# A change to a kernel

A Trainium2 kernel in raw Bass. Each change is traced through the code before it is run; then its result is given, and at the end why.

## The inputs

From the reference program:

~~~python
D_MODEL = 1024
BATCH = 1
SEQ = 256
DEPTH = 2
DEC_BATCH = 8
DEC_SEQ = 1
PAST_LEN = 2048
PAGE_SIZE = 128
N_EVEN = (DEPTH + 1) // 2
N_ODD = DEPTH // 2
MIX_A = D_MODEL // 2
MIX_B = D_MODEL - MIX_A
HG_HEAD_DIM = 128
HG_HEADS = MIX_A // HG_HEAD_DIM
GDN_HEAD_DIM = 128
GDN_HEADS = MIX_B // GDN_HEAD_DIM
GDN_CONV = 4
POOL_WINDOWS = (2, 4, 8, 16)
POOL_GROUPS = len(POOL_WINDOWS)
POOL_GROUP_DIM = D_MODEL // POOL_GROUPS
POOL_BUF = max(POOL_WINDOWS) - 1
D_FF = ((8 * D_MODEL // 3 + 127) // 128) * 128
IN_EVEN = 4 * MIX_A + 4 * MIX_B + 2 * GDN_HEADS
HG_CHUNK = 32
GDN_CHUNK = 64
EPS = 1e-6
kernel_name = 'hybrid_hgrn2_gdn_pool_decoder_step'
~~~

The reference program's inputs, by name, type and shape:

~~~text
x_prompt: float32 [1, 256, 1024]
x_sample: float32 [8, 1, 1024]
state_hgrn: float32 [1, 8, 4, 128, 128]
state_gdn: float32 [1, 8, 4, 128, 128]
state_gdn_conv: float32 [1, 8, 3, 1536]
state_pool: float32 [1, 8, 15, 1024]
hgrn_lb: float32 [1, 512]
w_in_even: float32 [1, 1024, 4104]
hgrn_norm_w: float32 [1, 128]
gdn_conv_w: float32 [1, 4, 1536]
gdn_a_log: float32 [1, 4]
gdn_dt_bias: float32 [1, 4]
gdn_norm_w: float32 [1, 128]
w_out_even: float32 [1, 1024, 1024]
pool_w_in: float32 [1, 1024, 1024]
pool_w_group: float32 [1, 4, 256, 256]
pool_scale: float32 [1, 1024]
norm_ffn1: float32 [2, 1024]
ffn1_w_gate: float32 [2, 1024, 2816]
ffn1_w_up: float32 [2, 1024, 2816]
ffn1_w_down: float32 [2, 2816, 1024]
norm_mix: float32 [2, 1024]
norm_ffn2: float32 [2, 1024]
ffn2_w_gate: float32 [2, 1024, 2816]
ffn2_w_up: float32 [2, 1024, 2816]
ffn2_w_down: float32 [2, 2816, 1024]
final_norm: float32 [1024]
~~~

## The kernel

This version passes the check below. Parts that the changes do not touch are left out, as marked.

~~~python
from contextlib import ExitStack
import numpy as np
import concourse.bass as bass
from concourse import mybir
F32 = mybir.dt.float32
F32R = mybir.dt.float32r
BF16 = mybir.dt.bfloat16
U16 = mybir.dt.uint16
ALU = mybir.AluOpType
ACT = mybir.ActivationFunctionType
P = 128
EPS = 1e-6
PROMPT, NSAMP = 256, 8
TOK = PROMPT + NSAMP
CH = PROMPT // P
# ... lines 16 to 19 left out
HEADS, DH = 4, 128
# ... lines 21 to 27 left out
LEVELS = 7
# ... lines 29 to 48 left out
def build(nc, A, O_):
# ... lines 50 to 56 left out
    with ctx:
# ... lines 58 to 67 left out
        ident = sb("ident", [P, P])
# ... lines 69 to 72 left out
        lvl = sb("lvl", [P, 2 * LEVELS + 1, P], BF16)
# ... lines 74 to 85 left out
        with ExitStack() as ffn_space:
            padding("a_hi_start", 8, ffn_space)
            a_hi = sb("a_hi", [P, KF, ROW], F32R, ffn_space)[:, :, 0:TOK]
            padding("a_lo_start", 0, ffn_space)
            a_lo = sb("a_lo", [P, KF, ROW], F32R, ffn_space)[:, :, 0:TOK]
            sg = sb("sg", [P, 2, TOK], on=ffn_space)
            pr = sb("pr", [P, 2, TOK], on=ffn_space)
        XH = sb("XH", [P, KD * TOK])
        XL = sb("XL", [P, KD * TOK])
        HS1, HS2 = XL[:, 0:512], XL[:, 512:1024]
        PT = sb("PT", [P, 32, TOK])
        C = sb("C", [P, CT, TOK])
        O = sb("O", [P, KD, TOK])
        DEC = sb("DEC", [P, 8, P])
        AT = sb("AT", [P, 8, P])
        qscale = sb("qscale", [P, 1])
# ... lines 102 to 126 left out
        PTf = PT[:, :, :].rearrange("p a b -> p (a b)")
        QP, KS = PTf[:, 16 * TOK:16 * TOK + 1024], PTf[:, 16 * TOK + 1024:16 * TOK + 2048]
        ATT = PTf[:, 16 * TOK + 2048:16 * TOK + 3072].rearrange("p (i n) -> p i n", n=P)
        hnf = hn[:, :, :].rearrange("p a b -> p (a b)")
        QG, TOTS = hnf[:, 0:1024], hnf[:, 1024:2048]
        HVT = PTf[:, 0:1024].rearrange("p (i n) -> p i n", n=P)
        HKT = PTf[:, 1024:2048].rearrange("p (i n) -> p i n", n=P)
        GG = sb("GG", [P, 4, TOK])
# ... lines 135 to 142 left out
        def total(l):
            off = sum(1024 >> (m + 1) for m in range(l))
            return TOTS[:, off:off + (512 >> l)]
# ... lines 146 to 148 left out
        KVH = sb("KVH", [P, 2, 32], F32R)
# ... lines 150 to 159 left out
        ps = ctx.enter_context(nc.psum_tensor("ps", [P, 8, 512], F32))
        psA = ps[:, 4:6, :].rearrange("p b (i n) -> p (b i) n", n=P)
        psC = ps[:, 0:2, :].rearrange("p b (i n) -> p (b i) n", n=P)
# ... lines 163 to 166 left out
        (hi_done, lo_done, used, silu_done, prod_done, ahi_done, alo_done, res_done,
         x_done, sq_done, ss_done, root_done, rstd_done, xwhi_done, xwlo_done,
         gate_done, sg_done, p_ready, const_done,
         pooled, dve_chain, act_chain, pool_chain) = [sem(n) for n in (
             "hi_done", "lo_done", "used", "silu_done", "prod_done", "ahi_done",
             "alo_done", "res_done", "x_done", "sq_done", "ss_done", "root_done", "rstd_done",
             "xwhi_done", "xwlo_done", "gate_done", "sg_done", "p_ready", "const_done", "pooled", "dve_chain",
             "act_chain", "pool_chain")]
        stage_sem = {}
        def st(name):
            if name not in stage_sem:
                stage_sem[name] = sem(name)
            return stage_sem[name]
        PROW = VN[:, 0:2, :].rearrange("p i n -> p (i n)")[:, 0:KD * 23]
        block = ctx.enter_context(nc.Block())
        rstd2 = rstd[:, :].unsqueeze(1).broadcast_to([P, 2, TOK])
        def group_w(half):
            return (DEC, AT)[half][:, :, :].rearrange("p a b -> p (a b)").rearrange("p (a n) -> p a n", n=256)
# ... lines 185 to 206 left out
        def span(c):
            return slice(2 * P - 1, P - 1, -1) if c else slice(0, P)
        def tiles(a, l, side):
            return a.rearrange("p h (j two r) -> p h j two r", two=2, r=1 << l)[:, :, :, side, :]
        turned = [(slice(0, P), slice(0, P)), (slice(P, PROMPT), span(1)), (slice(PROMPT, TOK), slice(PROMPT, TOK))]
# ... lines 212 to 215 left out
        def both(a, step, l, mixed=False):
            h = 1 << l
            dims = [[step, 2], [2 * h, a.shape[1] // (2 * h)], [1, h]]
            if mixed:
                dims[0], dims[1] = dims[1], dims[0]
            return bass.AP(a.tensor, a.offset, [list(a.ap[0])] + dims)
        @block.sync
        def _(sp):
# ... lines 224 to 262 left out
            for n, b in enumerate(PROJ):
                for half in range(2):
                    load(S_PROJ + 2 * n + half, half_block(w_in[0], b, half))
            for q, (n, half) in enumerate(WO):
                load(S_WOUT + q, half_block(w_out[0], n, half))
# ... lines 268 to 272 left out
            for c, half in ((0, 0), (0, 1), (1, 0)):
                sp.wait_ge(st(f"y_ok{half}"), c + 1)
                sp.dma_start(y_prompt[0, c * P:(c + 1) * P, half * 512:(half + 1) * 512],
                             PTf[:, c * D + half * 512:c * D + half * 512 + 512]).then_inc(st("y_out"), 16)
# ... lines 277 to 279 left out
        def even_scalar(act, tick, link, norm, root):
            A = nc.scalar
            def slots(lo, hi):
                for q in range(lo, hi):
                    tick(S_PROJ + q)
            def tap0(c0):
                act.wait_ge(p_ready, c0 // 2 + 2 if c0 == 8 else (2 if c0 == 4 else 4))
                for c in range(c0, c0 + 4):
                    w = C_CONV + (CONV - 1) * CT + c
                    ins = A.activation(conv_acc(c), PT[:, 16 + c, 0:PROMPT], ACT.Identity, scale=par[:, w:w + 1])
# ... lines 290 to 296 left out
            A.activation(GB[:, 6, :], GB[:, 7, :], ACT.Sigmoid).then_inc(st("gate_act"), 1)
            link(A.activation(GB[:, 1, :], GB[:, 0, :], ACT.Abs))
            link(A.activation(GB[:, 3, :], GB[:, 1, :], ACT.Exp, scale=-1.0))
# ... lines 300 to 307 left out
            for g in range(2):
                for c in range(CH):
                    A.activation(C[:, 4 * g:4 * g + 4, c * P:(c + 1) * P], conv_sums(g, c), ACT.Silu)
            A.activation(C[:, 0:8, PROMPT:TOK], C[:, 0:8, PROMPT:TOK], ACT.Silu).then_inc(st("conv_silu"), 1)
            slots(14, 15)
            act.wait_ge(st("tok_T"), 1)
            A.copy(SMALL[:, 0:32], ps[:, 6, 0:32]).then_inc(st("gb_tok"), 1)
# ... lines 315 to 319 left out
            A.copy(SMALL[:, 128:160], ps[:, 7, 32:64]).then_inc(st("bs"), 1)
# ... lines 321 to 326 left out
            A.activation(SMALL[:, 48:56], SMALL[:, 40:48], ACT.Exp, scale=-1.0).then_inc(st("ebt"), 1)
# ... lines 328 to 333 left out
            for c in range(CH):
                A.activation(C[:, 8:12, c * P:(c + 1) * P], conv_sums(2, c), ACT.Silu)
            A.activation(C[:, 8:12, PROMPT:TOK], C[:, 8:12, PROMPT:TOK], ACT.Silu).then_inc(st("conv_silu"), 1)
            def decay_state(j):
                act.wait_ge(st(f"samp_in{j if j < 6 else j - 6}"), 16 if j < 6 else 32)
                h = j % 4
                for b in range(NSAMP):
                    col = SMALL[:, 96 + 8 * h + b:97 + 8 * h + b] if j < 4 else GG[:, h, PROMPT + b:PROMPT + b + 1]
                    ins = A.activation(SV(j)[:, b, :], SV(j)[:, b, :], ACT.Identity, scale=col)
# ... lines 343 to 346 left out
                slots(22 + j, 23 + j)
            act.wait_ge(p_ready, 10)
# ... lines 349 to 365 stand in the diff
            act.wait_ge(st("samp_read"), 1)
            A.copy(READS, ps[:, 6, :]).then_inc(st("read_rows"), 1)
# ... lines 368 to 370 left out
            A.copy(HVT, psD).then_inc(st("tiles_copied"), 1)
            act.wait_ge(st("samp_vn"), 1)
            A.copy(KVH[:, 0, :].rearrange("p (h b) -> p h b", h=4), C[:, 4:8, PROMPT:TOK])
            A.copy(KVH[:, 1, :], WV[:, 0, :]).then_inc(st("kv_hi"), 1)
            slots(31, 32)
            act.wait_ge(st("kv_T"), 1)
            for h in range(HEADS):
                ins = A.activation(KM[:, h, :], ps[0:96, 6, 256:384], ACT.Identity, scale=headm[:, h:h + 1])
            ins.then_inc(st("km"), 1)
            gates = [lambda: A.activation(PT[:, 12:16, :], PT[:, 12:16, :], ACT.Sigmoid),
                     lambda: A.activation(PT[:, 28:32, :], PT[:, 28:32, :], ACT.Silu).then_inc(st("gates"), 1)]
            def read_rows(y):
                act.wait_ge(st("samp_read"), y + 2)
                A.copy(HREADS[y], ps[:, 7, 0:128]).then_inc(st("read_rows"), 1)
            for l in range(1, LEVELS):
                act.wait_ge(st("inv_x"), l)
                if l == 1:
                    act.wait_ge(st("inv"), 1)
                A.copy(X, psX).then_inc(st("inv_xc"), 1)
                if l > 1:
                    act.wait_ge(st("inv_u"), l - 1)
                    for side, bank in ((0, psV), (1, psT)):
                        if l < LEVELS - 1:
                            ins = A.copy(tiles(UP, l, side), tiles(bank, l, side))
                        else:
                            ins = A.copy(U[:, 4 * side:4 * side + 4, :], bank)
                    ins.then_inc(st("inv"), 1)
                if l == 3:
                    act.wait_ge(p_ready, 16)
                    gates[0]()
                if l == 1:
                    act.wait_ge(st("kv3"), 1)
                    A.copy(KVH[:, 0, :], SMALL[:, 192:224])
                    A.copy(KVH[:, 1, :].rearrange("p (h b) -> p h b", h=4), PT[:, 8:12, PROMPT:TOK])\
                        .then_inc(st("kv_hi"), 1)
                if l == LEVELS - 1:
                    gates[1]()
                    read_rows(1)
                    act.wait_ge(st("gates"), 1)
                    A.activation(PT[:, 12:16, :], PT[:, 12:16, :], ACT.Identity, scale=par[:, C_HGN:C_HGN + 1])
                    A.activation(PT[:, 28:32, :], PT[:, 28:32, :], ACT.Identity, scale=par[:, C_GDN:C_GDN + 1])\
                        .then_inc(st("gates"), 1)
                if l in READ:
                    decay_state(READ[l])
                if l == 4:
                    read_rows(0)
            act.wait_ge(st("s1_mm"), 1)
            A.copy(S1[:, :, :], psA[:, 0:4, :]).then_inc(st("s1"), 1)
            act.wait_ge(st("tiles_T"), 5)
            A.copy(HKT, psC).then_inc(st("tiles_copied"), 1)
            act.wait_ge(st("hs_mm"), 1)
            A.copy(HS1, ps[:, 2, :]).then_inc(st("hs1"), 1)
# ... lines 423 to 425 left out
            A.activation(hn[:, 0:4, 0:PROMPT], psC.rearrange("p (h c) t -> p h (c t)", h=4), ACT.Square)
# ... lines 427 to 430 left out
            A.activation(RN[:, 0:HALF], ps[:, 2, 0:HALF], ACT.Sqrt, bias=eps[:, 0:1], scale=1.0 / DH).then_inc(st("norm_root"), 1)
            samples_stored(act, (4, 5))
            def round_o(tiles):
                for k in tiles:
                    act.wait_ge(st("o_norm"), k + 1)
                    A.copy(x_hi[:, k, :], O[:, k, :]).then_inc(st("o_hi"), 1)
            round_o(range(2))
            act.wait_ge(st("o_mm"), 1)
            for c in range(CH):
# ... lines 440 to 443 left out
            A.activation(RN2[:, 0:HALF], ps[:, 6, 0:HALF], ACT.Sqrt, bias=eps[:, 0:1], scale=1.0 / DH).then_inc(st("norm_root"), 1)
# ... lines 445 to 463 left out
        def _(act):
            chain = [0]
            def link(ins):
                chain[0] += 1
                ins.then_inc(act_chain, 1)
                act.wait_ge(act_chain, chain[0])
            def tick(s, i=None):
# ... lines 471 to 476 left out
                nc.scalar.copy(w_hi[:, w % SPL, :], raw[:, w % RAW, :]).then_inc(hi_done, 1)
# ... lines 478 to 481 left out
            def scaled(n, d):
                out = parts(n)[0][:, d, :] if n < 6 else XH[:, d * TOK:(d + 1) * TOK]
                nc.scalar.activation(out, x[:, d, :], ACT.Identity,
                                     scale=par[:, 8 * n + d:8 * n + d + 1]).then_inc(xwhi_done, 1)
            def norm(n, tiles=range(KD)):
                if tiles[0] == 0:
                    nc.scalar.activation(seed[:, :], eps[:, 0:1], ACT.Sqrt)
                for z in tiles:
# ... lines 490 to 500 left out
            def ffn(n):
                s0, b0 = S_FFN[n], NB * n
                def silu(b, i=None):
# ... lines 504 to 506 left out
                    nc.scalar.activation(sg[:, :, :], pr[:, :, :], ACT.Silu).then_inc(silu_done, 1)
                def round_a(b, i=None):
                    act.wait_ge(prod_done, v(b + 1, i, 2))
                    f = 2 * (b - b0) if i is None else i * 4 + 2 * (b - b0)
                    nc.scalar.copy(a_hi[:, bass.ds(f, 2), :], pr[:, :, :]).then_inc(ahi_done, 1)
# ... lines 512 to 556 left out
            def quarter(s, y):
                nc.scalar.copy(w_hi[:, s, y * BLK:(y + 1) * BLK], raw[:, s, y * BLK:(y + 1) * BLK])\
# ... lines 559 to 596 left out
            for c in range(CH):
                act.wait_ge(st("y_T"), 2 * c + 1)
                nc.scalar.activation(PTf[:, c * D:c * D + 512], ps[:, 2 + 2 * c, :], ACT.Identity,
                                     scale=rinv[:, c:c + 1]).then_inc(st("y_ok0"), 1)
# ... lines 601 to 604 left out
        def even_vector(dve, tick, link, residual, weighted, root_inverse):
# ... lines 606 to 611 left out
            def slots(lo, hi):
                for q in range(lo, hi):
# ... lines 614 to 616 left out
            def tap(c0, j):
                back = CONV - 1 - j
                for c in range(c0, c0 + 4):
                    w = C_CONV + j * CT + c
                    acc = conv_acc(c)[:, back:PROMPT]
                    ins = V.scalar_tensor_tensor(acc, PT[:, 16 + c, 0:PROMPT - back], par[:, w:w + 1], acc, ALU.mult,
                                                 ALU.add)
                return ins
# ... lines 625 to 632 stand in the diff
            dve.wait_ge(st("ab_in"), 48)
            V.tensor_tensor(WAB[:, :, 0:8], WAB[:, :, 0:8], par[:, 8:16].unsqueeze(2).broadcast_to([P, KD, 8]), ALU.mult)\
                .then_inc(st("wab"), 1)
# ... lines 636 to 644 left out
            for to, tok in turned:
                ins = V.tensor_copy(GB[:, 7, to], ps[0:8, 7, tok])
# ... lines 647 to 668 left out
            dve.wait_ge(p_ready, 6)
            def wall(j):
                return par[:, C_CONV + j * CT:C_CONV + (j + 1) * CT].unsqueeze(2).broadcast_to([P, CT, NSAMP])
# ... lines 672 to 674 left out
            link(V.tensor_tensor(cs, PT[:, 16:28, PROMPT:TOK], wall(CONV - 1), ALU.mult))
# ... lines 676 to 684 left out
            for y in range(2):
                ins = V.tensor_tensor(SMALL[0:8, 256 + 32 * y:288 + 32 * y].rearrange("p (h b) -> p h b", h=4),
                                      GB[:, 5 + y, PROMPT:TOK].unsqueeze(1).broadcast_to([8, 4, NSAMP]),
                                      ident[0:8, 4 * y:4 * y + 4].unsqueeze(2).broadcast_to([8, 4, NSAMP]), ALU.mult)
# ... lines 689 to 726 left out
            def by_chunk(a):
                return a[:, :, :].rearrange("p (c h) n -> p c h n", c=CH)
            def masks(a):
                return a[:, :, :].unsqueeze(2).broadcast_to([P, CH, 4, P])
# ... lines 731 to 748 left out
            smp = slice(PROMPT, TOK)
# ... lines 750 to 764 left out
            def kv_parts(y, keys, values):
# ... lines 766 to 768 left out
                hi = KVH[:, :, :].bitcast(F32)
                k3, v3 = KV3[:, 0], KV3[:, 1]
                V.tensor_copy(k3[:, 0:2, :], hi[:, 0, :].unsqueeze(1).broadcast_to([P, 2, 32]))
                V.tensor_copy(v3[:, 0:3:2, :], hi[:, 1, :].unsqueeze(1).broadcast_to([P, 2, 32]))
                V.tensor_tensor(hb(k3[:, 2, :]), keys, hb(hi[:, 0, :]), ALU.subtract)
                V.tensor_tensor(hb(v3[:, 1, :]), values, hb(hi[:, 1, :]), ALU.subtract).then_inc(st("kv3"), 1)
            def kv_rows(y):
# ... lines 776 to 778 left out
                if y:
                    V.tensor_tensor(KM[:, :, :], ps[0:96, 7, 256:384].unsqueeze(1).broadcast_to([96, HEADS, P]),
                                    headm[:, :].unsqueeze(2).broadcast_to([96, HEADS, P]), ALU.mult)
                V.tensor_tensor(VM[:, :, :], ps[0:96, 7, 384:512].unsqueeze(1).broadcast_to([96, NSAMP, P]),
                                diagm[:, :].unsqueeze(2).broadcast_to([96, NSAMP, P]), ALU.mult)\
                    .then_inc(st("kv_rows"), 1)
            idb = ident[:, :].unsqueeze(1).broadcast_to([P, 8, P])
            def mask(m, n=4):
                return lvl[:, m, :].bitcast(U16).unsqueeze(1).broadcast_to([P, n, P])
            def halves(m, l, side, n=4):
                return half_cols(lvl[:, m, :].bitcast(U16), l, side).unsqueeze(1).broadcast_to([P, n, P >> (l + 1), 1 << l])
            def parts_of(bank, l):
                v = bank.rearrange("p h (c j r) -> p h c j r", c=CH, r=1 << l)
                return v[:, :, 0], v[:, :, 1]
            def merge(a, l, bank):
                c0, c1 = parts_of(bank, l)
# ... lines 795 to 803 stand in the diff
            link(V.tensor_copy(UP, idb[:, 0:4, :]))
            slots(27, 28)
            dve.wait_ge(st("gdn_in"), 1)
            for side, m in ((0, LEVELS), (1, 0)):
                ins = V.copy_predicated(tiles(UP, 1, side), halves(m, 1, side), tiles(AT[:, 0:4, :], 1, side))
# ... lines 809 to 811 left out
            V.copy_predicated(T[:, 4:8, :], mask(LEVELS), psX)
            V.copy_predicated(T[:, 0:4, :], mask(0), psX).then_inc(st("inv_tc"), 1)
            slots(29, 30)
# ... lines 815 to 823 stand in the diff
                for bh in range(2):
                    ins = V.tensor_copy(HQ4[:, :, z, bh, :, 2 * z + bh], hq[:, :, z, bh, :])
# ... lines 826 to 833 left out
            V.memset(ATT[:, :, :], 0.0).then_inc(st("hg_merge"), 1)
            dve.wait_ge(st("read_T"), 1)
            V.tensor_copy(hbb(hb(rdq)), rd[:, :, :, :, 0])
# ... lines 837 to 857 stand in the diff
                dve.wait_ge(st("samp_dec"), j + 1)
                dve.wait_ge(st("samp_outer"), j + 1)
                V.tensor_tensor(SV(j), SV(j), psD, ALU.add).then_inc(st("samp_new"), 1)
            kv_rows(0)
# ... lines 862 to 867 stand in the diff
                elif r == LEVELS - 1:
                    dve.wait_ge(st("inv"), r)
                    V.copy_predicated(tiles(U[:, 4:8, :], r, 1), halves(r, r, 1), tiles(psT, r, 1))
                    V.copy_predicated(tiles(U[:, 0:4, :], r, 0), halves(LEVELS + r, r, 0), tiles(psT, r, 0))\
                        .then_inc(st("inv"), 1)
                if r == LEVELS:
                    dve.wait_ge(st("tiles_T"), 4)
                    read_columns(1)
                    V.tensor_tensor(KT[:, :, :], psA, SMALL[:, 80:88].unsqueeze(2).broadcast_to([P, 8, P]), ALU.mult)\
                        .then_inc(st("kt"), 1)
                    dve.wait_ge(st("vn_mm"), 1)
                    V.tensor_tensor(VN[:, 0:4, :], psB[:, 0:4, :], beta[:, 0:4].unsqueeze(2).broadcast_to([P, 4, P]),
                                    ALU.mult).then_inc(st("vn"), 1)
                dve.wait_ge(st("hg_att"), r + 1)
                if r == 0:
# ... lines 883 to 891 stand in the diff
                new_state(r)
                if r == 1:
                    kv_parts(1, hb(SMALL[:, 192:224]), PT[:, 8:12, smp])
# ... lines 895 to 902 left out
            dve.wait_ge(st("qk4"), 4)
            V.tensor_tensor(WV[:, 2, :], ps[:, 7, 128:160], vn, ALU.mult)
# ... lines 905 to 911 stand in the diff
            link(V.tensor_tensor(VN[:, 4:8, :], psA[:, 4:8, :],
                                 SMALL[:, 52:56].unsqueeze(2).broadcast_to([P, 4, P]), ALU.mult))
            V.tensor_tensor(VT[:, 4:8, :], VT[:, 4:8, :], VN[:, 4:8, :], ALU.subtract).then_inc(st("rhs1"), 1)
            dve.wait_ge(st("s1"), 1)
            V.tensor_tensor(S2[:, :, :], S1[:, :, :], SMALL[:, 68:72].unsqueeze(2).broadcast_to([P, 4, P]), ALU.mult)
            dve.wait_ge(st("hs1"), 1)
            dve.wait_ge(st("hg_tot"), 1)
            link(V.tensor_tensor(hs2v, hs1v, totc, ALU.mult))
            dve.wait_ge(st("vn_mm"), 2)
            dve.wait_ge(st("rhs1"), 1)
            V.tensor_tensor(VN[:, 4:8, :], psB[:, 0:4, :], beta[:, 4:8].unsqueeze(2).broadcast_to([P, 4, P]), ALU.mult)\
                .then_inc(st("vn"), 1)
            dve.wait_ge(st("hs_mm"), 2)
            V.tensor_tensor(HS2, HS2, ps[:, 3, :], ALU.add).then_inc(st("hs2"), 1)
            dve.wait_ge(st("gates"), 2)
            dve.wait_ge(st("norm_sq"), 2)
            V.tensor_tensor(O[:, 0:4, 0:PROMPT], psC.rearrange("p (h c) t -> p h (c t)", h=4),
                            PT[:, 12:16, 0:PROMPT], ALU.mult)
            V.tensor_tensor(O[:, 0:4, smp], O[:, 0:4, smp], PT[:, 12:16, smp], ALU.mult).then_inc(st("o_gated"), 1)
# ... lines 931 to 956 left out
            for c in range(CH):
                V.tensor_tensor(O[:, 4:8, c * P:(c + 1) * P], psA[:, 4 * c:4 * c + 4, :], PT[:, 28:32, c * P:(c + 1) * P],
                                ALU.mult)
            V.tensor_tensor(O[:, 4:8, smp], O[:, 4:8, smp], PT[:, 28:32, smp], ALU.mult).then_inc(st("o_gated"), 1)
# ... lines 961 to 982 left out
        def odd_vector(dve, tick, link, residual, root_inverse):
# ... lines 984 to 994 left out
            V.tensor_tensor(SMALL[:, 64:128].rearrange("p (g n) -> p g n", g=4), ps[:, 1, 0:64].rearrange("p (g n) -> p g n", g=4),
                            cnt[:, :, 15:16].broadcast_to([P, 4, 16]), ALU.mult).then_inc(st("hist_sums"), 1)
            end = PAD + PROMPT
            for m, gi in enumerate(GROUPS):
                pair, w = slice(2 * gi, 2 * gi + 2), WINDOWS[gi]
                dve.wait_ge(used, S_PIN + 2 * m + 2)
                z = (2 * m + 2) % 8
                V.tensor_tensor(up[:, pair, PAD:], ps[:, z:z + 2, 0:TOK], rstd2, ALU.mult).then_inc(st("pool_u"), 1)
# ... lines 1003 to 1006 left out
                for step in range(gi + 1):
                    back = 1 << step
                    lo = 2 * back - 1
# ... lines 1010 to 1032 left out
        def _(dve):
            chain = [0]
            def link(ins):
                chain[0] += 1
                ins.then_inc(dve_chain, 1)
                dve.wait_ge(dve_chain, chain[0])
# ... lines 1039 to 1056 left out
            def weighted(n, z):
                dve.wait_ge(xwhi_done, 8 * n + z + 1)
                d = tile_of(n, z)
                hi, lo = parts(n)
# ... lines 1061 to 1067 left out
            def ffn(n):
# ... lines 1069 to 1076 left out
                def factor(b, i=None):
                    dve.wait_ge(silu_done, v(b + 1, i, 2))
                    nc.vector.tensor_tensor(sg[:, :, :], sg[:, :, :], rstd2, ALU.mult).then_inc(sg_done, 1)
# ... lines 1080 to 1194 left out
            nc.vector.tensor_tensor(PTf[:, 2 * D:2 * D + KD * NSAMP].rearrange("p (k b) -> p k b", k=KD),
                                    XH[:, :].rearrange("p (k t) -> p k t", k=KD)[:, :, PROMPT:TOK],
                                    rsam[:, :].unsqueeze(1).broadcast_to([P, KD, NSAMP]), ALU.mult).then_inc(st("y_ok1"), 1)
        def even_tensor(pe, mm, three, blk_slot, first_slots, xw_slot):
            tr = nc.tensor.transpose
# ... lines 1200 to 1202 left out
            def slots(lo, hi):
                for q in range(lo, hi):
# ... lines 1205 to 1207 left out
                    elif n >= 2 and q % 2 == 0:
                        pe.wait_ge(p_ready, n - 1)
# ... lines 1210 to 1256 left out
            for y, t0 in ((0, 4), (1, 0)):
                if y:
                    pe.wait_ge(st("qk_n"), 1)
                for h in range(4):
                    rows = slice(32 * h, 32 * h + 32)
                    for i in range(2):
                        one = 32 * h + 4 * t0 + 8 * i
                        ins = mm(ps[:, 4 + h, i * HALF:(i + 1) * HALF], ident[rows, one:one + 1].broadcast_to([32, P]),
# ... lines 1265 to 1279 left out
            for i, (c, h) in enumerate(ch):
                ins = tr(psB[:, i, :], C[:, 8 + h, c * P:(c + 1) * P], ident[:, :])
# ... lines 1282 to 1284 left out
            for i in range(8):
                ins = tr(psA[:, i, :], AT[:, i, :], ident[:, :])
# ... lines 1287 to 1291 left out
            def kv_rows(y):
# ... lines 1293 to 1295 left out
                for z in range(2):
                    ins = tr(ps[0:96, 7 if y or z else 6, 256 + 128 * z:384 + 128 * z], KV3[:, z].rearrange("p a b -> p (a b)"),
                             ident[:, :])
# ... lines 1299 to 1313 left out
            for h in range(4):
                ins = tr(ps[:, 6, h * P:(h + 1) * P], READS[:, h * P:(h + 1) * P], ident[:, :])
            ins.then_inc(st("read_T"), 1)
            slots(30, 31)
            pe.wait_ge(p_ready, 15)
            for i, (h, c) in enumerate(hc):
                ins = tr(psD[:, i, :], PT[:, 8 + h, c * P:(c + 1) * P], ident[:, :])
# ... lines 1321 to 1323 left out
            def read_back(y):
                pe.wait_ge(st("read_rows"), y + 2)
                tr(ps[:, 7, 256 + y * P:256 + (y + 1) * P], HREADS[y], ident[:, :]).then_inc(st("read_T"), 1)
            for r in range(LEVELS + 1):
                inverse = 1 <= r < LEVELS
                if r == 1:
                    pe.wait_ge(p_ready, 16)
                if inverse:
                    pe.wait_ge(st("inv_tc"), r)
                    for h in range(4):
                        ins = mm(psX[:, h, :], AT[:, h, :], both(T[:, 4 + h, :], (1 << r) - 512, r), start=True, stop=True)
                    ins.then_inc(st("inv_x"), 1)
                if 2 <= r < LEVELS:
                    for c, bank in ((1, psV), (0, psT)):
                        for h in range(4):
                            ins = tr(bank[:, h, :], T[:, 4 * (1 - c) + h, :], ident[:, :])
                    ins.then_inc(st("inv_u"), 1)
                if r == LEVELS:
                    pe.wait_ge(st("inv"), LEVELS)
                    for i, (c, h) in enumerate(ch):
                        ins = tr(psA[:, i, :], C[:, 4 + h, c * P:(c + 1) * P], ident[:, :])
# ... lines 1345 to 1348 left out
                    ins.then_inc(st("vn_mm"), 1)
                if r == 0:
                    pe.wait_ge(st("hg_q"), 1)
                    pe.wait_ge(st("tiles_copied"), 2)
                else:
                    pe.wait_ge(st("hg_merge"), r + 1)
# ... lines 1355 to 1365 stand in the diff
                    for h in range(4):
                        if r < LEVELS - 1:
                            ins = mm(psT[:, h, :], UP[:, h, :], X[:, h, :], start=True, stop=True)
                        else:
# ... lines 1370 to 1376 stand in the diff
                    key_query(1)
                    kv_rows(1)
# ... lines 1379 to 1400 left out
                ins = mm(psA[:, h, :], KT[:, h, :], VN[:, h, :], start=True, stop=True)
            ins.then_inc(st("s1_mm"), 1)
# ... lines 1403 to 1409 stand in the diff
                ins = mm(psA[:, 4 + h, :], C[:, 4 + h, P:2 * P], S1[:, h, :], start=True, stop=True)
            ins.then_inc(st("s1_mm"), 1)
            pe.wait_ge(st("tiles_copied"), 3)
            pe.wait_ge(st("samp_new"), 8)
            for y in range(2):
                for h in range(4):
                    ins = mm(ps[:, 2 + y, h * P:(h + 1) * P], HKT[:, 2 * h + y, :], HVT[:, 2 * h + y, :], start=True,
# ... lines 1417 to 1420 left out
                ins = mm(psB[:, h, :], U[:, h, :], VT[:, 4 + h, :], start=True, stop=True)
            ins.then_inc(st("vn_mm"), 1)
# ... lines 1423 to 1432 stand in the diff
                for i in range(2):
                    for h in range(4):
# ... lines 1435 to 1437 left out
            def factors(y, f):
                pe.wait_ge(st("norm_r"), y + 2)
                for h in range(4):
                    rows = slice(32 * h, 32 * h + 32)
                    for i in range(2):
                        row = 32 * h + 8 * i
                        ins = mm(ps[:, 4 * y + h, i * HALF:(i + 1) * HALF], ident[rows, row:row + 1].broadcast_to([32, P]),
# ... lines 1445 to 1463 left out
            for q, (n, half) in enumerate(WO):
# ... lines 1465 to 1468 left out
                for k4 in range(4):
                    k = 4 * half + k4
                    if (q, k4) == (0, 1):
                        mean_squares(1, 6)
                    if (q, k4) == (1, 2):
# ... lines 1474 to 1477 left out
                    for j in range(2):
                        ins = three(ps[:, 2 * n + j, 0:TOK], s, k4 * BLK + j * P, x_hi[:, k, :], x_lo[:, k, :],
                                    k == 0, k == KD - 1)
                ins.then_inc(used, 1)
        def odd_tensor(pe, mm, three, first_slots, xw_slot):
            tr = nc.tensor.transpose
# ... lines 1484 to 1509 left out
        def _(pe):
            mm = nc.tensor.matmul
            def three(out, s, c0, hi, lo, first, last):
                wh = w_hi[:, s % SPL, c0:c0 + P]
                wl = w_lo[:, s % SPL, c0:c0 + P]
                out, hi, lo = out[:, ::-1], hi[:, ::-1], lo[:, ::-1]
                mm(out, wh, hi, start=first, stop=False)
                mm(out, wh, lo, start=False, stop=False)
                return mm(out, wl, hi, start=False, stop=last)
            def blk_slot(s, half, banks, i=None, k_wait=None, hi=x_hi, lo=x_lo, order=range(KD)):
# ... lines 1520 to 1651 left out
        def _(pool):
            G = nc.gpsimd
            n_chain = [0]
            def link(ins):
                n_chain[0] += 1
                ins.then_inc(pool_chain, 1)
                pool.wait_ge(pool_chain, n_chain[0])
            link(G.memset(ident[:, :], 0.0))
            G.affine_select(out=ident[:, :], in_=ident[:, :], compare_op=ALU.not_equal, fill=1.0, base=0,
# ... lines 1661 to 1684 left out
            G.memset(lvl[:, 0:2 * LEVELS, :], 0.0)
            link(G.tensor_copy(lvl[:, 2 * LEVELS, :], ident[:, :]))
            for l in range(LEVELS):
# ... lines 1688 to 1690 left out
                for m, side, lo, hi in ((l, 1, 0, h - 1), (LEVELS + l, 0, h, 2 * h - 1)):
                    part = lvl[:, m, :].rearrange("p (j two r) -> p j two r", two=2, r=h)[:, :, side, :]
                    link(G.memset(part, 1.0))
                    link(G.affine_select(out=part, in_=part, compare_op=ALU.is_ge, fill=0.0, base=-lo,
                                         pattern=pat, channel_multiplier=1))
                    link(G.affine_select(out=part, in_=part, compare_op=ALU.is_ge, fill=0.0, base=hi,
                                         pattern=neg, channel_multiplier=-1))
            link(G.memset(qscale[:, :], 1.0))
            for h in range(4):
                ins = G.memset(qscale[32 * h:32 * h + 16, :], DH ** -0.5)
# ... lines 1701 to 1736 left out
            pool.wait_ge(p_ready, 6)
            G.tensor_copy(CROW.rearrange("p (c r) -> p c r", c=CT), PT[:, 16:16 + CT, PROMPT - 3:TOK]).then_inc(st("crow"), 1)
            pool.wait_ge(st("crow"), 1)
            pool.dma_start(conv_p[:, :], CROW).then_inc(st("conv_rows_out"), 16)
            pool.wait_ge(st("hg_g"), 1)
# ... lines 1742 to 1749 stand in the diff
                ins = G.tensor_tensor(out, *sides, ALU.mult)
                if l < LEVELS - 1:
                    link(ins)
# ... lines 1753 to 1764 left out
            pool.dma_start(hg_p[0, 0].rearrange("h k v -> k h v"), HS2.rearrange("p (h n) -> p h n", h=4))\
# ... lines 1766 to 1770 left out
            for half in range(2):
                pool.wait_ge(used, S_FFN[2] + 10 + 12 * half)
                pool.dma_start(group_w(half), pool_grp[0, 2 * half:2 * half + 2]
# ... lines 1774 to 1791 left out
_OUTS = [(1, PROMPT, D), (P, KD * NSAMP), (1, 1, HEADS, DH, DH), (1, 1, HEADS, DH, DH), (P, CT * (CONV - 1 + NSAMP)),
         (P, KD * (PBUF + NSAMP)), (1, NSAMP, HEADS, DH, DH), (1, NSAMP, HEADS, DH, DH), (1, NSAMP, CONV - 2, 3 * MIX),
# ... lines 1794 to 1826 left out
    arrays, ins, outs = {}, [], []
# ... lines 1828 to 1836 left out
~~~

## The check

Each version is built for the chip and then run in the instruction-level simulator with its race detector on. The run must end, and the outputs must be finite and agree with the reference within bounds. A version can fail by a data race, a semaphore race, a deadlock, NaN or inf, wrong values, a read of memory that it has not written, or a refusal by the build. The simulator fills memory that was never written with NaN and refuses most reads of bytes that still belong to an earlier tile.

## Change 1, to the kernel above

~~~diff
--- before.py
+++ after.py
@@ -349,17 +349,20 @@
             act.wait_ge(st("conv"), 2)
             act.wait_ge(st("crow"), 1)
             qa, fa = PT[:, 0:4, :], PT[:, 4:8, :]
-            qpv = QP.rearrange("p (h t) -> p h t", h=4)
-            ksv = KS.rearrange("p (h t) -> p h t", h=4)
-            A.activation(GG[:, :, :], fa, ACT.Sigmoid).then_inc(st("hg_g"), 1)
-            A.activation(ksv, fa[:, :, 0:PROMPT], ACT.Sigmoid, scale=-1.0)
+            qpv, ksv = [a.rearrange("p (c h t) -> p c h t", c=CH, h=4) for a in (QP, KS)]
+            for to, tok in turned:
+                ins = A.activation(GG[:, :, to], fa[:, :, tok], ACT.Sigmoid)
+            ins.then_inc(st("hg_g"), 1)
+            for c in range(CH):
+                A.activation(ksv[:, c], fa[:, :, span(c)], ACT.Sigmoid, scale=-1.0)
             A.activation(SMALL[:, 192:224].rearrange("p (h b) -> p h b", h=4), fa[:, :, PROMPT:TOK],
                          ACT.Sigmoid, scale=-1.0)
             slots(26, 27)
             act.wait_ge(st("tiles_T"), 1)
             A.copy(VT[:, :, :], psB).then_inc(st("tiles_copied"), 1)
             slots(27, 28)
-            A.activation(qpv, qa[:, :, 0:PROMPT], ACT.Silu)
+            for c in range(CH):
+                A.activation(qpv[:, c], qa[:, :, span(c)], ACT.Silu)
             A.activation(SMALL[:, 224:256].rearrange("p (h b) -> p h b", h=4), qa[:, :, PROMPT:TOK],
                          ACT.Silu).then_inc(st("hg_in"), 1)
             slots(28, 30)
@@ -625,8 +628,9 @@
             def evac(n):
                 dve.wait_ge(used, S_PROJ + 2 * n + 2)
                 b, z = PROJ[n], proj_bank(n)
-                V.tensor_tensor(PT[:, 2 * b:2 * b + 2, :], ps[:, z:z + 2, 0:TOK], rstd2, ALU.mult)\
-                    .then_inc(p_ready, 1)
+                for to, tok in turned if b in (4, 5) else [(slice(0, TOK), slice(0, TOK))]:
+                    ins = V.tensor_tensor(PT[:, 2 * b:2 * b + 2, to], ps[:, z:z + 2, tok], rstd2[:, :, tok], ALU.mult)
+                ins.then_inc(p_ready, 1)
             slots(0, 2)
             root_inverse(1)
             evacuate(0)
@@ -795,9 +799,7 @@
                 V.copy_predicated(tiles(a[:, 4:8, :], l, 0), halves(LEVELS + l, l, 0), c0)
                 return V.copy_predicated(tiles(a[:, 0:4, :], l, 1), halves(l, l, 1), c1)
             def merge_att(l):
-                return V.copy_predicated(tiles(ATT, l, 1),
-                                         halves(l, l, 1, 8),
-                                         tiles(psC, l, 1))
+                return merge(ATT, l, psC[:, 0:4, :])
             dve.wait_ge(st("conv_rows_out"), 16)
             V.tensor_copy(T[:, :, :], idb)
             slots(26, 27)
@@ -815,9 +817,9 @@
             dve.wait_ge(st("hg_in"), 1)
             link(V.tensor_scalar(SMALL[:, 224:256], SMALL[:, 224:256], DH ** -0.5, None, ALU.mult))
             V.tensor_tensor(WV[:, 3, :], SMALL[:, 192:224], SMALL[:, 224:256], ALU.mult).then_inc(st("samp_kq"), 1)
-            link(V.scalar_tensor_tensor(QG.rearrange("p (h t) -> p h t", h=4), QP.rearrange("p (h t) -> p h t", h=4),
-                                        DH ** -0.5, GG[:, :, 0:PROMPT], ALU.mult, ALU.mult))
-            V.tensor_scalar(QP, QP, DH ** -0.5, None, ALU.mult).then_inc(st("hg_q"), 1)
+            link(V.tensor_scalar(QP, QP, DH ** -0.5, None, ALU.mult))
+            V.tensor_tensor(*[a.rearrange("p (c h t) -> p c h t", c=CH, h=4) for a in (QG, QP)],
+                            GG[:, :, 0:PROMPT].rearrange("p h (c t) -> p c h t", c=CH), ALU.mult).then_inc(st("hg_q"), 1)
             dve.wait_ge(st("qk_zero"), 2)
             hq = SMALL[:, 224:256].rearrange("p (y z bh bl) -> p y z bh bl", y=2, z=2, bh=2)
             for z in range(2):
@@ -837,21 +839,18 @@
             link(V.tensor_tensor(hbb(hb(tmp2)), hbb(C[:, 8:12, smp]), rd[:, :, :, :, 1], ALU.subtract))
             V.tensor_tensor(vn, tmp2, SMALL[:, 128:160], ALU.mult).then_inc(st("samp_vn"), 1)
             kv_parts(0, C[:, 4:8, smp], hb(vn))
-            g = GG[:, :, 0:PROMPT]
             def level_update(l):
                 half = 1 << l
-                n = 1024 // (2 * half)
+                n = 512 // half
                 if l == 0:
-                    gv = g.rearrange("p h (j two) -> p h j two", two=2)
-                    lb, rb = gv[:, :, :, 0], gv[:, :, :, 1]
-                    q4 = QG.rearrange("p (h j two) -> p h j two", h=4, two=2)[:, :, :, 1]
-                    k4 = KS.rearrange("p (h j two) -> p h j two", h=4, two=2)[:, :, :, 0]
+                    k4, q4 = [bass.AP(a.tensor, a.offset + y, [list(a.ap[0]), [512 + 1 - 2 * y, 2], [P, 4], [2, P // 2]])
+                              for y, a in ((0, KS), (1, QG))]
+                    lb, rb = [bass.AP(GG, GG[:, :, :].offset + y, [list(GG[:, :, :].ap[0]), [P + 1 - 2 * y, 2], [TOK, 4], [2, P // 2]])
+                              for y in (0, 1)]
                 else:
-                    tv = total(l - 1).rearrange("p (j two) -> p j two", two=2)
-                    q4 = QG.rearrange("p (j two r) -> p j two r", two=2, r=half)[:, :, 1, :]
-                    k4 = KS.rearrange("p (j two r) -> p j two r", two=2, r=half)[:, :, 0, :]
-                    lb = tv[:, :, 0].unsqueeze(2).broadcast_to([P, n, half])
-                    rb = tv[:, :, 1].unsqueeze(2).broadcast_to([P, n, half])
+                    k4, q4 = both(KS[:, 0:512], 512 + half, l), both(QG[:, half:half + 512], 512 - half, l)
+                    lb, rb = [bass.AP(t.tensor, t.offset + y, [list(t.ap[0]), [n + 1 - 2 * y, 2], [2, n // 2], [0, half]])
+                              for y, t in ((0, total(l - 1)), (1, total(l - 1)))]
                 V.tensor_tensor(k4, k4, rb, ALU.mult).then_inc(st("hg_k"), 1)
                 V.tensor_tensor(q4, q4, lb, ALU.mult).then_inc(st("hg_lvl"), 1)
             def new_state(j):
@@ -862,6 +861,10 @@
             evacuate(15)
             for r in range(LEVELS + 1):
                 if 1 <= r < LEVELS:
+                    dve.wait_ge(st("hg_lvl"), r - 1)
+                    dve.wait_ge(st("hg_merge"), r + 1)
+                    dve.wait_ge(st("hg_att"), r + 1)
+                    merge_att(r - 1).then_inc(st("hg_merge"), 1)
                     dve.wait_ge(st("inv_t"), r)
                 if 1 <= r < LEVELS - 1:
                     merge(T, r, psT).then_inc(st("inv_tc"), 1)
@@ -883,9 +886,10 @@
                     dve.wait_ge(st("hg_merge"), 1)
                     V.copy_predicated(ATT[:, :, :], mask(2 * LEVELS, 8), psC).then_inc(st("hg_merge"), 1)
                 else:
-                    dve.wait_ge(st("hg_lvl"), r - 1)
-                    dve.wait_ge(st("hg_merge"), r + 1)
-                    merge_att(r - 1).then_inc(st("hg_merge"), 1)
+                    if r == LEVELS:
+                        dve.wait_ge(st("hg_lvl"), r - 1)
+                        dve.wait_ge(st("hg_merge"), r + 1)
+                        merge_att(r - 1).then_inc(st("hg_merge"), 1)
                     if r == 2:
                         dve.wait_ge(st("hg_tot"), 1)
                     level_update(r - 1)
@@ -905,7 +909,7 @@
             link(V.tensor_tensor(hb(WV[:, 4, :]), hb(ps[:, 7, 160:192]), PT[:, 8:12, smp], ALU.mult))
             V.tensor_tensor(O[:, 4:8, smp], hb(rdq), hb(WV[:, 2, :]), ALU.add).then_inc(st("so"), 1)
             V.tensor_tensor(O[:, 0:4, smp], hb(SMALL[:, 256:288]), hb(WV[:, 4, :]), ALU.add).then_inc(st("so"), 1)
-            totc = total(LEVELS - 1).rearrange("p (h c) -> p h c", h=4)[:, :, 1:2].broadcast_to([P, 4, P])
+            totc = total(LEVELS - 1)[:, 4:8].unsqueeze(2).broadcast_to([P, 4, P])
             hs1v, hs2v = [a.rearrange("p (h n) -> p h n", h=4) for a in (HS1, HS2)]
             dve.wait_ge(st("s1_mm"), 2)
             dve.wait_ge(st("ebt"), 1)
@@ -1355,11 +1359,16 @@
                     if r > 1:
                         pe.wait_ge(st("hg_lvl"), r - 1)
                 def attention(lo, hi):
-                    for i in range(lo, hi):
-                        ins = mm(psC[:, i, :], KS[:, i * P:(i + 1) * P], (QG if r else QP)[:, i * P:(i + 1) * P], start=True,
-                                 stop=True)
+                    for h in range(lo, hi):
+                        one, two = slice(h * P, (h + 1) * P), slice((4 + h) * P, (5 + h) * P)
+                        if r:
+                            ins = mm(psC[:, h, :], both(KS[:, one], 512 + (1 << (r - 1)), r - 1, True),
+                                     both(QG[:, two], (1 << (r - 1)) - 512, r - 1), start=True, stop=True)
+                        else:
+                            mm(psC[:, h, :], KS[:, one], QP[:, one], start=True, stop=True)
+                            ins = mm(psC[:, 4 + h, :], KS[:, two], QP[:, two], start=True, stop=True)
                     return ins
-                attention(0, 4)
+                attention(0, 4).then_inc(st("hg_att"), 1)
                 if inverse:
                     pe.wait_ge(st("inv_xc"), r)
                     pe.wait_ge(st("inv"), r)
@@ -1370,7 +1379,6 @@
                             ins = mm(psT[:, h, :], X[:, h, :], both(U[:, h, :], 512 + (1 << r), r, True), start=True,
                                      stop=True)
                     ins.then_inc(st("inv_t"), 1)
-                attention(4, 8).then_inc(st("hg_att"), 1)
                 if r == 5:
                     read_back(0)
                 if r == 2:
@@ -1403,7 +1411,7 @@
             pe.wait_ge(st("hg_k"), LEVELS)
             pe.wait_ge(st("hg_merge"), LEVELS + 2)
             for i in range(8):
-                ins = tr(psC[:, i, :], KS[:, i * P:(i + 1) * P], ident[:, :])
+                ins = tr(psC[:, i, :], KS[:, (4 * (i % 2) + i // 2) * P:(4 * (i % 2) + i // 2 + 1) * P], ident[:, :])
             ins.then_inc(st("tiles_T"), 1)
             pe.wait_ge(st("s1"), 1)
             for h in range(4):
@@ -1423,10 +1431,10 @@
             pe.wait_ge(st("hs1"), 1)
             pe.wait_ge(st("hg_lvl"), LEVELS)
             for h in range(4):
-                mm(psC[:, 2 * h, :], HVT[:, 2 * h, :], ATT[:, 2 * h, :], start=True, stop=True)
-                q1 = QG[:, (2 * h + 1) * P:(2 * h + 2) * P]
+                mm(psC[:, 2 * h, :], HVT[:, 2 * h, :], ATT[:, h, :], start=True, stop=True)
+                q1 = QG[:, (4 + h) * P:(5 + h) * P][:, ::-1]
                 mm(psC[:, 2 * h + 1, :], HS1[:, h * P:(h + 1) * P], q1, start=True, stop=False)
-                ins = mm(psC[:, 2 * h + 1, :], HVT[:, 2 * h + 1, :], ATT[:, 2 * h + 1, :], start=False, stop=True)
+                ins = mm(psC[:, 2 * h + 1, :], HVT[:, 2 * h + 1, :], ATT[:, 4 + h, ::-1], start=False, stop=True)
             ins.then_inc(st("ho_mm"), 1)
             def mean_squares(y, bank):
                 pe.wait_ge(st("norm_sq"), y + 2)
@@ -1742,8 +1750,8 @@
             for l in range(LEVELS):
                 out = total(l)
                 if l == 0:
-                    gv = GG[:, :, 0:PROMPT].rearrange("p h (j two) -> p h j two", two=2)
-                    out, sides = out.rearrange("p (h j) -> p h j", h=4), (gv[:, :, :, 0], gv[:, :, :, 1])
+                    gv = GG[:, :, 0:PROMPT].rearrange("p h (c j two) -> p c h j two", c=CH, two=2)
+                    out, sides = out.rearrange("p (c h j) -> p c h j", c=CH, h=4), (gv[:, :, :, :, 0], gv[:, :, :, :, 1])
                 else:
                     tv = total(l - 1).rearrange("p (j two) -> p j two", two=2)
                     sides = (tv[:, :, 0], tv[:, :, 1])
~~~

### Trace

1. Hunks, in order.
- Scalar queue: KS (`ksv`) and QP (`qpv`) become chunk-major, and GG, KS and QP have chunk 1 stored time-reversed. `hg_g` moves to the last of three writes.
- `evac`: PT[:, 8:12] (b = 4, 5) is written in three pieces, chunk 1 reversed, with one `p_ready`.
- `merge_att`: now `merge(ATT, l, psC[:, 0:4, :])`, bank 0 only.
- `hg_q`: QP is scaled first and linked, then QG = QP*GG.
- `level_update`: new access patterns on KS, QG, GG and `total`.
- Vector loop: for r = 1..6 the attention merge moves ahead of `inv_t`. It stays in place for r = 7.
- `totc`: now `total(6)[:, 4:8]`.
- Tensor queue: attention becomes four packed matmuls for r > 0 and eight for r = 0. `hg_att` moves up and `attention(4, 8)` goes away.
- Transposes of KS are re-indexed, final products use `ATT[:, h]` and `ATT[:, 4+h, ::-1]`, and the pool's level-0 totals become chunk-major.

2. GG, KS, QP. `span(1)` is slice(255, 127, -1), which is 128 elements, so stored position m of chunk 1 holds token 255-m. `ksv[:, c]` is [P, 4, 128] at 512c + 128h, and `fa[:, :, span(c)]` has that shape. The sample piece of `turned` writes GG[:, :, 256:264] unchanged, so `decay_state` sees its old columns. All three GG writes are on the in-order scalar queue, and the last one carries `hg_g`.

3. `evac`. Is the source order right, given that `three` writes `out[:, ::-1]` from `hi[:, ::-1]`? Both are reversed, so PSUM keeps token order. The pieces read `ps[:, z:z+2, tok]` with `rstd2[:, :, tok]` and write PT at `to`; they cover 0:128, 128:256 and 256:264. The Vector engine is strict FIFO, so the increment on the third follows the first two, and there is still one per n. The reader `tr(psD[:, i, :], PT[:, 8 + h, c * P:...])` waits for `p_ready` 15, and HVT rows of chunk 1 come out reversed like KS. The sample users `PT[:, 8:12, smp]` are unaffected.

4. `hg_q`. QG used to be linked and now only carries `hg_q`. Does the Vector engine read QG in `level_update(0)` with nothing ordering it? The tensor queue waits for `hg_q` 1 before the r = 0 attention, whose last matmul raises `hg_att`. Vector waits for `hg_att` 1 at r = 0 and 2 at r = 1 before touching QG. That chain orders it. QP's own scaling is waited on by `link` before QG reads it. The starred list supplies out and in0, and GG rearranged to p c h t has shape [P, 2, 4, 128].

5. Packed attention at r = 1, l = 0, h = 0. The stationary side is `both(KS[:, 0:128], 513, 0, True)`: dims [2, 64], [513, 2], [1, 1]. Even column m is chunk 0 key m, and odd m is 513 + (m-1) = 512 + m, chunk 1 key m. The moving side is `both(QG[:, 512:640], -511, 0)`: dims [-511, 2], [2, 64], [1, 1]. Columns 0..63 are chunk 1 even queries, and 64..127 start at 512-511 = 1, chunk 0 odd queries. At l = 3 the side step is 520 for keys and -504 for queries, giving 8 blocks of 8. At l = 6 keys use [128, 1], [576, 2], [1, 64], and queries step 64-512 = -448, reaching position 64 of chunk 0. For h = 3 queries start at 896, so no index is negative or past 1024.

6. Does `merge` take these columns to the right heads? `parts_of` splits bank columns into c0 (0..63) and c1 (64..127). c0 goes to `a[:, 4:8, :]`, side 0, with mask LEVELS + l; c1 goes to `a[:, 0:4, :]`, side 1, with mask l. Mask l on side 1 keeps rows 0..h-1 of each block, and LEVELS + l on side 0 keeps rows h..2h-1. In reversed chunk 1 the earlier keys are the right half and the later queries the left, as required. The garbage cross products are masked off.

7. Row 0 of the loop. Eight matmuls fill psC as c*4 + h, and `mask(2 * LEVELS, 8)` copies the diagonal into ATT with that layout. ATT was zeroed first.

8. `level_update`. At l = 0, keys: offset 0, chunk step 513 (even, then odd). Queries: offset 1, step 511 (odd, then even). GG left: offset 0, step 129; right: offset 1, step 127. Keys take the later block's product and queries the earlier block's, in both chunks. At l = 1, n = 256 and `total(0)` has 512 columns, 256 per chunk. `both(KS[:, 0:512], 514, 1)` is [2][128][2] and the factor is [255, 2], [2, 128], [0, 2]: shapes agree. At l = 6, n = 8 and `total(5)` has 16: [7, 2], [2, 4], [0, 64] against [576, 2], [128, 4], [1, 64]. Agreement again. No pattern exceeds three free dims, the count `halves` copies already use.

9. Pool totals. `total(0)` is written as (c h j), and adjacent pairs stay within one chunk and head through level 6. `total(6)` has eight values ordered c*4 + h, so `[:, 4:8]` is chunk 1. Reversal leaves products of whole blocks alone.

10. Semaphore counts. `hg_merge`: memset 1, r = 0 gives 2, r = 1..6 give 3..8, r = 7 gives 9. The tensor queue waits r + 1 each trip from r = 1 on and LEVELS + 2 = 9 at the end. `hg_att` rises once per trip, to 8. `hg_lvl` is r after trip r, and waits ask r - 1. Level updates still follow `hg_att` r + 1, so no matmul of that trip is reading KS or QG. RAW between levels is covered by the `hg_lvl` wait, now in the moved block for r = 1..6.

11. Can the moved merge deadlock? At r, Vector needs `hg_att` r + 1. The tensor queue gets there with `inv_tc` r, `hg_merge` r + 1 and `hg_lvl` r - 1, all raised in Vector's trip r - 1 or earlier. Vector formerly waited for `inv_t`, which lies after this attention on the tensor queue, so nothing later is demanded.

12. Bank conflicts. After `hg_att` the tensor queue writes psT, and psC next only after `hg_merge`. psT's definition is left out; the old code wrote psC and psT in the same stretch and kept both, so they are distinct. With `attention(4, 8)` gone, nothing writes banks 0 and 1 while Vector reads them.

13. Tail. KS tile 4*(i%2) + i//2 for i = 2h + c gives chunk c, head h, matching `HKT[:, 2 * h + y, :]` and HVT, both with reversed rows, so the sum is unchanged. `ATT[:, 4 + h, ::-1]` and the reversed q1 put output columns back in token order. The 2h + 1 group opens with `start=True` and closes before the next start in its bank.

14. Legality. The strided three-dim stationary operand is the least familiar form. It steps only inside a partition's row, and fp32 needs no separate weight load. The Trainium skill describes an operand as one start address with step and count pairs, and 576 is well within its 16-bit step. GG passed to `bass.AP` is indexed as a handle just as PT is; `sb` is left out.

15. Weighing. No fault was found. The riskiest access is QG's unlinked write before `level_update(0)`, closed by `pe.wait_ge(st("hg_q"), 1)` followed by `hg_att`. Remaining risk lies in omitted users of the old layouts and the new stationary pattern. The forecast is a pass.

Verdict before the run: it passes the check (chance of passing: 86 in 100).

### Result

The version was refused by the build.

~~~text
AssertionError: matmul: the stationary operand (lhsT) lowers to [[8448, 128], [2, 64], [513, 2]], which must be a [K, M] pattern with exactly one free dimension (got 3 dims including the partition dim); slice or rearrange lhsT so its free dims merge (the compiler back end: "RHS AP can only have one free dimension")
  line 1517, in build: @block.tensor
  line 1628, in _: even_tensor(pe, mm, three, blk_slot, first_slots, xw_slot)
  line 1371, in even_tensor: attention(0, 4).then_inc(st("hg_att"), 1)
  line 1365, in attention: ins = mm(psC[:, h, :], both(KS[:, one], 512 + (1 << (r - 1)), r - 1, True),
~~~

## Trying a fix

The message is a build refusal at `attention`: `lhsT` lowers to [[8448, 128], [2, 64], [513, 2]], two free dimensions beside the partitions. At r = 1, `both(KS[:, one], 512 + (1 << (r - 1)), r - 1, True)` has the steps 2, 513 and 1; the last has count 1 and drops out. The change put this interleaving of two chunks' keys on the stationary side, where one free dimension is allowed. No single step walks the needed keys, 0, 513, 2, 515. A repair must supply plain key slices and still fill bank 0 as `merge` reads it. `merge` takes columns 64 to 127 with chunk 0 rows, columns 0 to 63 with chunk 1 rows, and masks the rest. So each chunk's 128 keys can meet its own 64 queries. Printed `both` calls elsewhere in `mm` are moving operands.

~~~diff
--- before.py
+++ after.py
@@ -1363,6 +1363,7 @@
                         one, two = slice(h * P, (h + 1) * P), slice((4 + h) * P, (5 + h) * P)
                         if r:
-                            ins = mm(psC[:, h, :], both(KS[:, one], 512 + (1 << (r - 1)), r - 1, True),
-                                     both(QG[:, two], (1 << (r - 1)) - 512, r - 1), start=True, stop=True)
+                            for side, own in ((0, two), (1, one)):
+                                late = QG[:, own].rearrange("p (j two r) -> p j two r", two=2, r=1 << (r - 1))[:, :, side, :]
+                                ins = mm(psC[:, h, 64 * side:64 * side + 64], KS[:, own], late, start=True, stop=True)
                         else:
                             mm(psC[:, h, :], KS[:, one], QP[:, one], start=True, stop=True)
~~~

Both stationary slices are now 128 contiguous columns. The 64 moving columns keep the order `parts_of` expects, and masked rows are still discarded. The last of eight matmuls carries `hg_att`, so counts stand, and each product starts and stops alone, so clearing bits in the shared bank harms no sum. The vector block was traced before this refusal. The pool block and all values and races remain untried, and omitted users of reversed data are the main risk. Chance of passing: 85 in 100.

The patched version passed the check.

The pass confirms that contiguous key slices are accepted and that the early merge and the reversed layout hold in the simulator; the patched version was not run on a chip. The patch cures the fault for the check. It gives up the interleaved key operand: for `r > 0` a trip has eight matmuls with 64 moving columns each in place of four with 128. Bank 0 alone still receives them, and no other printed line needs mending.

## Why change 1 failed

The deciding rule comes from the build: outside the DoubleRow modes, a matmul's lhsT must have exactly one free dimension after its dims are merged. The moving operand is not under it, so the calls of `both` on `T` and `U`, always the third argument, were accepted. Before the change these lines were protected by the plain slice `KS[:, i * P:(i + 1) * P]`. No later level merges either: at level 6 the dims are [576, 2], [1, 64], and 576 is not 64.

On a chip. The build refuses this version, so no program exists and nothing reaches a chip.

The trace in hindsight. Step 14 went wrong. It called "the strided three-dim stationary operand" the least familiar form, then passed it on grounds that do not reach the question: it stays inside a partition's row, and 576 fits the 16-bit step. Those hold for operands in general and say nothing of the limit on lhsT. Its remark that "fp32 needs no separate weight load" gives no freedom in the pattern either.

Step 5 had already computed the stationary dims, but checked only which elements they reach. The printed code gave a warning: both earlier uses of `both` in a matmul stand in the moving place. Among the printed matmuls, only the changed attention call puts a two-level pattern in the second argument. Step 15 then called QG's write the riskiest access and forecast a pass, although the new stationary pattern it listed last was the fault.

Step 6 held, and the patched version rests on it: the two column halves go to different chunks, and the cross products were masked off anyway, so the keys never had to be interleaved. Steps 8, 10 and 11, on the level factors, the counts and the moved merge, also hold.

To carry over. When a change packs or interleaves a matmul operand by access pattern, reduce the dims of the stationary one and check that they merge into a single free dimension. A pattern that is accepted as the moving operand does not show that it may be stationary.
